# A change to a kernel

A Trainium2 kernel in raw Bass for eight cores. Each change is traced through the code before it is run; then its result is given, and at the end why.

## The inputs

From the reference program:

~~~python
D_MODEL = 1024
BATCH = 32
SEQ = 256
DEPTH = 1
DEC_BATCH = 4
DEC_SEQ = 2048
PAST_LEN = 256
GRID_W = 64
GLA_WIDTH = 512
GLA_HEADS = 4
GLA_DK = 64
GLA_DV = 128
QK_W = GLA_HEADS * GLA_DK
GLA_LOWRANK = 16
GLA_TAU = 16.0
GLA_CHUNK = 64
CONV_WIDTH = 512
CONV_K = 3
MIX_WIDTH = GLA_WIDTH + CONV_WIDTH
D_FF = 2816
N_MOD = 9
EPS = 1e-6
SPLITS = [QK_W, QK_W, GLA_WIDTH, GLA_WIDTH, GLA_LOWRANK, GLA_LOWRANK, CONV_WIDTH, CONV_WIDTH, CONV_WIDTH]
IN_COLS = sum(SPLITS)
SPLIT_IDX = list(np.cumsum(SPLITS)[:-1])
kernel_name = "hybrid_gla_shortconv_diffusion_step"
def setup_inputs(seed: int = 0) -> dict:
    key = jax.random.key(seed)
    ks = jax.random.split(key, 32)
    nrm = lambda i, shape, s: jax.random.normal(ks[i], shape, jnp.float32) * s
    gain = lambda i, shape: 1.0 + 0.05 * jax.random.normal(ks[i], shape, jnp.float32)
    return {
        "x_prompt": nrm(0, (BATCH, SEQ, D_MODEL), 1.0),
        "x_sample": nrm(1, (DEC_BATCH, DEC_SEQ, D_MODEL), 1.0),
        "state_gla": nrm(2, (DEC_BATCH, DEPTH, 2, GLA_HEADS, GLA_DK, GLA_DV), 0.5),
        "c": nrm(3, (DEC_BATCH, D_MODEL), 1.0),
        "c_ctx": nrm(4, (D_MODEL,), 1.0),
        "w_ada": nrm(5, (DEPTH, D_MODEL, N_MOD * D_MODEL), D_MODEL ** -0.5),
        "b_ada": nrm(6, (DEPTH, N_MOD * D_MODEL), 0.02),
        "norm_ffn1": gain(7, (DEPTH, D_MODEL)),
        "w1_ffn1": nrm(8, (DEPTH, D_MODEL, D_FF), D_MODEL ** -0.5),
        "w3_ffn1": nrm(9, (DEPTH, D_MODEL, D_FF), D_MODEL ** -0.5),
        "w2_ffn1": nrm(10, (DEPTH, D_FF, D_MODEL), D_FF ** -0.5),
        "norm_mix": gain(11, (DEPTH, D_MODEL)),
        "w_in": nrm(12, (DEPTH, D_MODEL, IN_COLS), D_MODEL ** -0.5),
        "w_decay": nrm(13, (DEPTH, 2, GLA_LOWRANK, QK_W), GLA_LOWRANK ** -0.5),
        "b_decay": nrm(14, (DEPTH, 2, QK_W), 0.1),
        "gla_norm": gain(15, (DEPTH, GLA_WIDTH)),
        "conv_w": nrm(16, (DEPTH, CONV_K, CONV_WIDTH), CONV_K ** -0.5),
        "w_out": nrm(17, (DEPTH, MIX_WIDTH, D_MODEL), MIX_WIDTH ** -0.5),
        "norm_ffn2": gain(18, (DEPTH, D_MODEL)),
        "w1_ffn2": nrm(19, (DEPTH, D_MODEL, D_FF), D_MODEL ** -0.5),
        "w3_ffn2": nrm(20, (DEPTH, D_MODEL, D_FF), D_MODEL ** -0.5),
        "w2_ffn2": nrm(21, (DEPTH, D_FF, D_MODEL), D_FF ** -0.5),
        "final_norm": gain(22, (D_MODEL,)),
    }
~~~

## The kernel

This version passes the check below. Parts that the changes do not touch are left out, as marked.

~~~python
import contextlib
from collections import deque, namedtuple
import numpy as np
import concourse.bass as bass
import concourse.mybir as mybir
from concourse.bass_utils import run_bass_kernel_spmd
F32 = mybir.dt.float32
BF16 = mybir.dt.bfloat16
AF = mybir.ActivationFunctionType
ALU = mybir.AluOpType
T = 2048
NB = 4
# ... lines 13 to 15 left out
KB = 1024
# ... lines 17 to 19 left out
SQ, TMP, RSTD = 180 * KB, 192 * KB, 196 * KB
# ... lines 21 to 25 left out
O_CT, O_OSB, O_RS, O_SQO = 180 * KB, 192 * KB, 196 * KB, 174 * KB
CVB = 2 * KB + 2304
O_WO = [152 * KB, 156 * KB, 120 * KB, 124 * KB]
CVR = [(120 + 2 * i) * KB for i in range(4)] + [(152 + 2 * i) * KB for i in range(4)]
G_TILE = 7 * KB
G_PART = {11: 0, 12: 1, 21: 2, 22: 3, "T1": 1, "T2": 4, "T3": 5, "T4": 6}
PROD = {1: ("A11", "B11"), 2: ("A12", "B21"), 3: ("S4", "B22"), 4: ("A22", "T4"), 5: ("S1", "T1"), 6: ("S2", "T2"), 7: ("S3", "T3")}
A_PART = {"A11": (0, 0), "A12": (0, 1), "A21": (1, 0), "A22": (1, 1)}
H_PART = {"B11": (0, 0), "B21": (4, 0), "B12": (0, 1), "B22": (4, 1)}
G_OF = {"B11": 11, "B21": 21, "B12": 12, "B22": 22}
Pair = namedtuple("Pair", "l hf i raw s g mp t")
Quad = namedtuple("Quad", "l hf ph q n raw s mp t")
Map = namedtuple("Map", "raw s g sil s5 w")
MAP1 = Map([138 * KB, 160 * KB, 152 * KB], [168 * KB, 182 * KB], 96 * KB, 190 * KB, 194 * KB, [176 * KB, 146 * KB])
MAP2 = Map([96 * KB, 104 * KB, 178 * KB], [162 * KB, 170 * KB], 112 * KB, 154 * KB, 158 * KB, [186 * KB, 192 * KB])
N_PAIRS = (5, 6)
SCAN = {0: list(range(16)), 1: list(range(15, -1, -1))}
ORD2 = [2, 3, 0, 1]
def tmp_off(i):
    return TMP + (2 * i if i < 2 else 2 * i - 8) * KB
def q_off(p, blk):
    return (112 if p == 0 else 160) * KB + blk * 2 * KB
def k_off(p, blk):
    if p == 0:
        return 144 * KB + blk * 2 * KB
    return (168 + blk * 2 if blk < 2 else 172 + blk * 2) * KB
def u_off(blk):
# ... lines 53 to 60 stand in the diff
        def dram(name, shape, kind="ExternalInput"):
            return nc.dram_tensor(name, shape, F32, kind=kind).ap()
        def sb(name, shape, dt):
            return es.enter_context(nc.sbuf_tensor("sb_" + name, shape, dt))
        self.x_d = dram("x", [NB, 128, 4096])
# ... lines 66 to 72 stand in the diff
        self.wqk_d = dram("w_qk", [4, 128, 1024])
        self.wv_d = dram("w_v", [128, 4096])
        self.wlr_d = dram("w_lr", [128, 256])
        self.wg_d = dram("w_g", [4, 128, 1024])
        self.wcv_d = dram("w_cv", [12, 128, 1024])
        self.wdec_d = dram("w_decay", [128, 512])
        self.wout_d = dram("w_out", [4, 128, 2048])
        self.xs_d = dram("xspill", [2, 128, 4096], kind="Internal")
        self.y_d = dram("y", [8, 128, T], kind="ExternalOutput")
        self.st_d = dram("st", [8, 2, 4, 64, 128], kind="ExternalOutput")
        self.arena = sb("arena", [128, 200 * KB // 2], BF16)
        self.vec = sb("vec", [128, 134], F32)
        self.modT = sb("modT", [128, 72], F32)
        self.der = sb("der", [128, 64], F32)
        self.identB = sb("identB", [128, 128], BF16)
        self.onesB = sb("onesB", [128, 128], BF16)
        self.maskFB = sb("mask", [128, 256], F32)
        self.s0sb = sb("s0sb", [128, 4, 128], F32)
        self.Wd = sb("Wd", [128, 4, 128], BF16)
        self.ea = sb("ea", [128, 2, 2, 16], F32)
        self.eaF = sb("eaF", [128, 2, 2, 16], F32)
        self.scB = sb("scB", [128, 8], BF16)
        self.warm = sb("warm", [128, 1], F32)
        self.rmask = sb("rmask", [128, 512], BF16)
        self.ps = es.enter_context(nc.psum_tensor("ps", [128, 8, 512], F32))
    def semaphore(self, name):
        if name not in self.sem:
            self.sem[name] = self.es.enter_context(self.nc.semaphore(name))
        return self.sem[name]
    def bf(self, off, n):
        return self.arena[:, off // 2: off // 2 + n]
    def f32(self, off, n):
        return self.arena[:, off // 2: off // 2 + 2 * n].bitcast(F32)
    def xv(self, kc, blk, n=1):
# ... lines 107 to 151 left out
class Queue:
    def __init__(self, chip, h, known, now):
        self.chip, self.h, self.known, self.now = chip, h, known, now
        self.count, self.passed = {}, {}
    def then_inc(self, ins, sem, *events):
        self.count[sem] = self.count.get(sem, 0) + 1
        ins.then_inc(self.chip.semaphore(sem), 1)
        for ev in events:
            self.now[ev] = (sem, self.count[sem])
    def dma_inc(self, ins, sem, *events):
        self.count[sem] = self.count.get(sem, 0) + 16
        ins.then_inc(self.chip.semaphore(sem), 16)
        for ev in events:
            self.now[ev] = (sem, self.count[sem])
    def wait_ge(self, *events):
        need = {}
        for ev in events:
            if ev is not None:
                sem, n = self.known.get(ev, ("start", 1))
                need[sem] = max(n, need.get(sem, 0))
        for sem, n in need.items():
            if n > self.passed.get(sem, 0):
                self.h.wait_ge(self.chip.semaphore(sem), n)
                self.passed[sem] = n
class Units(Queue):
    def __init__(self, chip, h, known, now):
        super().__init__(chip, h, known, now)
        self.x_at, self.h_at = {}, {}
        self.sqs, self.hb, self.rs = {}, [0, 1, 2, 3], {}
    def sq(self, nid, kc):
        off, n = self.sqs.get(nid, (SQ, 8))
        return self.chip.bf(off + kc % n * KB, 512)
    def rstd(self, nid):
# ... lines 185 to 194 stand in the diff
    copy_d = evict_d = load_w2t = down_plain = skip
    down_half = square_half = stats_half = root_half = final_half = skip
class Tensor(Units):
    def __init__(self, chip, h, known, now):
        super().__init__(chip, h, known, now)
        self.emptied = {}
    def mm(self, out, lhsT, rhs, start, stop, onto=False):
        return self.h.matmul(out, lhsT, rhs, start=start, stop=stop, skip_group_check=onto)
    def bank(self, b, by):
        self.wait_ge(self.emptied.get(b))
        self.emptied[b] = by
    def stats(self, nid, b, k0, n, last):
        c = self.chip
        if k0 == 0:
            self.bank(b, ("ln", nid))
        for kc in range(k0, k0 + n):
            self.wait_ge(("ones",), ("sq", nid, kc))
            ins = self.mm(c.ps[:, b, :], c.onesB[:], self.sq(nid, kc), kc == 0, kc == last)
        self.then_inc(ins, "pe_stats", ("stats", nid) if k0 + n == last + 1 else ("statg", nid, k0))
    def ada_mm(self, m, j, off, ready, opens, by):
        c = self.chip
        if opens:
            self.bank(6, by)
        self.wait_ge(ready, ("sc",))
        for h in range(2):
            ins = self.column(m * 8 + 2 * j + h, off + h * 2 * KB)
        self.then_inc(ins, "pe_ada", ("ada", m, j))
    def column(self, col, off):
        c = self.chip
        w3 = c.bf(off, 1024).rearrange("p (k f) -> p k f", f=128)
# ... lines 225 to 242 stand in the diff
            if b is None:
                continue
            w = c.bf(p.raw + q * 4 * KB, 2048).rearrange("p (k f) -> p k f", f=256)
            self.wait_ge(("raw",) + p[:3])
            if j == 0:
                self.bank(b, ("silu" if q == 0 else "gate", p[:3], part))
            for kc in (2 * j, 2 * j + 1):
                self.wait_ge(self.h_at[(kc, blk)])
                ins = self.mm(c.ps[:, b, :], w[:, kc, f * 128:(f + 1) * 128], c.hw(kc, blk), kc == 0, kc == 7)
            if j == 3:
                self.then_inc(ins, "pe_up", ("first", p[:3], part, q))
    def prod(self, p, j, m):
        c = self.chip
        x, y, v = 2 + m, m, 4 + m
        key = p[:3]
        a, b = PROD[j]
        if j == 1:
            self.wait_ge(("raw",) + key)
            self.bank(x, ("gate", key, 22) if m else ("silu", key, 22))
        elif j == 5:
            self.bank(v, ("gate", key, 12) if m else ("silu", key, 12))
            self.emptied[y] = ("gate", key, 21) if m else ("silu", key, 21)
        elif j == 6:
            self.wait_ge(("cx", key, 1, m))
        elif j == 2:
            self.wait_ge(("cx", key, 1, m))
# ... lines 269 to 278 left out
        for k in range(4):
# ... lines 280 to 286 left out
            ins = self.mm(c.ps[:, o, :], w[:, k, :], r, j in (1, 5) and k == 0, k == 3, j not in (1, 5))
        self.then_inc(ins, "pe_up", ("prod", key, j, m))
    def prod2(self, d, j):
# ... lines 290 to 294 left out
        if j == 1:
            self.wait_ge(("w2q",) + key)
            self.bank(x, ("ev", key, 7))
        elif j == 5:
            self.bank(v, ("ev", key, 3))
            self.emptied[y] = ("ev", key, 4)
# ... lines 301 to 315 left out
        for i in range(d.n):
# ... lines 317 to 319 left out
            ins = self.mm(c.ps[:, o, :], w[:, i, :], c.gt(d.mp.g + i * G_TILE, b if b[0] == "T" else G_OF[b]), j in (1, 5) and i == 0, i == d.n - 1, j not in (1, 5))
        self.then_inc(ins, "pe_down", ("prod2", key, j))
    def down_plain(self, l, hf, d, blk, t, w2, b):
        c = self.chip
        self.bank(b, ("xd", l, hf, d, blk))
        for i in range(12):
            self.wait_ge(("w2t", i), ("gate", (l, hf, 5 + i // 2), (11, 21, 12, 22)[t * 2 + i % 2]))
            ins = self.mm(c.ps[:, b, :], c.bf(w2[i], 1024)[:, d * 128:(d + 1) * 128],
                          c.gt(MAP2.g + i // 2 * G_TILE, (11, 21, 12, 22)[t * 2 + i % 2]), i == 0, i == 11)
        self.then_inc(ins, "pe_down", ("down", l, hf, d, blk))
    def down_half(self, d, blk, hf, w2, b):
        c = self.chip
        self.bank(b, ("xh", hf, d))
        for i in range(12):
            self.wait_ge(("gate", (1, 1, 5 + i // 2), (12, 22)[i % 2]))
            ins = self.mm(c.ps[:, b, 0:256], c.bf(w2[i], 1024)[:, d * 128:(d + 1) * 128],
                          c.gt(MAP2.g + i // 2 * G_TILE, (12, 22)[i % 2])[:, hf * 256:hf * 256 + 256], i == 0, i == 11)
        self.then_inc(ins, "pe_down", ("downh", hf, d))
    def stats_half(self, hf):
        c = self.chip
        b = 3 if hf else 7
        self.bank(b, ("lnh", hf))
        for d in range(8):
            self.wait_ge(("sqh", hf, d))
            ins = self.mm(c.ps[:, b, 0:256], c.onesB[:], c.bf(HT + hf * 4 * KB + d * 512, 256), d == 0, d == 7)
        self.then_inc(ins, "pe_stats", ("statsh", hf))
    def lr(self, blk, b):
        c = self.chip
        w3 = c.bf(O_WLR, 256).rearrange("p (k f) -> p k f", f=32)
        self.bank(b, ("lrc", blk))
        self.wait_ge(("wlr",))
        for kc in range(8):
            g = kc % 4
            self.wait_ge(self.h_at[(kc, blk)])
            ins = self.mm(c.ps[g * 32:(g + 1) * 32, b, :], w3[:, kc, :], c.hv(kc, blk), kc < 4, kc >= 4)
        self.then_inc(ins, "pe_proj", ("lr", blk))
    def v_unit(self, ch, b):
        c = self.chip
        blk, cc = ch // 4, ch % 4
        wv3 = c.bf(O_WV, 4096).rearrange("p (k f) -> p k f", f=512)
        self.bank(b, ("vc", ch))
        self.wait_ge(("wv",))
        for kc in range(8):
            ins = self.mm(c.ps[:, b, :], c.hv(kc, blk)[:, cc * 128:(cc + 1) * 128], wv3[:, kc, :], kc == 0, kc == 7)
        self.then_inc(ins, "pe_proj", ("v", ch))
    def ktok(self, p, blk, b):
        c = self.chip
        pb = c.ps[:, b, :].bitcast(BF16)
        self.bank(b, ("ktc", p, blk))
# ... lines 369 to 374 left out
    def decay(self, blk):
        c = self.chip
        self.wait_ge(("wd",), ("lrc", blk))
        for i in range(4):
            p, dr = i // 2, i % 2
            self.bank(4 + i, ("ux", blk, i))
            ins = self.mm(c.ps[:, 4 + i, :], c.Wd[:, dr * 2 + p, :], c.bf(O_LR + (blk % 2) * KB, 512), True, True)
            self.then_inc(ins, "pe_proj", ("dec", blk, i))
    def qk(self, p, w, blk):
# ... lines 384 to 386 left out
        self.bank(b, ("k" if w else "q", p, blk))
        self.wait_ge(("wqk", p * 2 + w))
        for kc in range(8):
            ins = self.mm(c.ps[:, b, :], w3[:, kc, :], c.hv(kc, blk), kc == 0, kc == 7)
        self.then_inc(ins, "pe_proj", ("qk", p, w, blk))
    def g_unit(self, hg, blk, b):
        c = self.chip
        w3 = c.bf(SQ + hg * 2 * KB, 1024).rearrange("p (k f) -> p k f", f=128)
        self.bank(b, ("sg", hg, blk))
        self.wait_ge(("wg", hg))
        for kc in range(8):
            ins = self.mm(c.ps[:, b, :], w3[:, kc, :], c.hv(kc, blk), kc == 0, kc == 7)
        self.then_inc(ins, "pe_proj", ("gp", hg, blk))
    def conv_mm(self, j, blk, part, b):
        c = self.chip
        w3 = c.bf(CVR[(j * 3 + part) % 8], 1024).rearrange("p (k f) -> p k f", f=128)
        self.bank(b, ("cv", j, blk, part))
        self.wait_ge(("wcv", j * 3 + part))
        for kc in range(8):
            ins = self.mm(c.ps[:, b, :], w3[:, kc, :], c.hv(kc, blk), kc == 0, kc == 7)
        self.then_inc(ins, "pe_proj", ("cvp", j, blk, part))
    def wout(self, blk, d, b):
        c = self.chip
        w3 = c.bf(O_WO[d // 2], 2048).rearrange("p (k f) -> p k f", f=256)
        self.bank(b, ("xw", d, blk))
        self.wait_ge(("wo", d // 2))
        for i, kk in enumerate((0, 1, 4, 5, 6, 7, 2, 3)):
            self.wait_ge(("mix", kk, blk))
            r = c.sgv(kk, blk) if kk < 4 else c.bf(cm_off(kk - 4, blk), 512)
            ins = self.mm(c.ps[:, b, :], w3[:, kk, (d % 2) * 128:(d % 2 + 1) * 128], r, i == 0, i == 7)
        self.then_inc(ins, "pe_wout", ("wout", blk, d))
    def state_mm(self, p, bi, dr, cs):
        c = self.chip
        b = 4 + bi % 4
        self.bank(b, ("W", p, bi, 3))
        for qq, ch in enumerate(cs):
            self.wait_ge(("ktc", p, ch // 4), ("vc", ch))
            for hh in range(2):
                ins = self.mm(c.ps[hh * 64:(hh + 1) * 64, b, qq * 128:(qq + 1) * 128],
# ... lines 426 to 428 left out
    def scores(self, p, ch):
        c = self.chip
        blk, cc = ch // 4, ch % 4
        o = (ch % 2) * 256
        if ch < 2:
            self.bank(4, None)
            self.bank(5, None)
# ... lines 436 to 438 left out
        for dr in range(2):
            for hh in range(2):
                ins = self.mm(c.ps[:, 4 + hh, o + dr * 128:o + (dr + 1) * 128], c.kview(p, dr, blk)[hh * 64:(hh + 1) * 64, cc * 128:(cc + 1) * 128],
                              c.qview(p, dr, blk)[hh * 64:(hh + 1) * 64, cc * 128:(cc + 1) * 128], True, True)
        self.then_inc(ins, "pe_score", ("score", p, ch))
        if ch >= 14:
            self.emptied[4] = self.emptied[5] = ("mask", p, 15)
    def pv_state(self, p, ch):
        c = self.chip
        blk, cc = ch // 4, ch % 4
        if cc == 0:
            for hh in range(2):
                self.bank(6 + hh, ("osb", p, blk, hh))
        for dr in range(2):
            self.wait_ge(("xp", p, dr, ch))
            for hh in range(2):
                self.mm(c.ps[:, 6 + hh, cc * 128:(cc + 1) * 128], c.xpv(dr, ch)[hh * 64:(hh + 1) * 64, :],
                        c.qview(p, dr, blk)[hh * 64:(hh + 1) * 64, cc * 128:(cc + 1) * 128], dr == 0 and ch % 2 == 0, False)
    def pv_local(self, p, ch):
# ... lines 458 to 460 left out
        for hh in range(2):
            vv = c.vview(ch)[:, (2 * p + hh) * 128:(2 * p + hh + 1) * 128]
            for dr in range(2):
                ins = self.mm(c.ps[:, 6 + hh, cc * 128:(cc + 1) * 128], vv, c.atv(ch)[:, hh * 256 + dr * 128:hh * 256 + (dr + 1) * 128],
                              False, dr == 1 and ch % 2 == 1)
        self.then_inc(ins, "pe_out", ("pv", p, ch))
    def onorm_b(self, p, blk, hh, b):
        c = self.chip
        self.bank(b, ("oln", p, blk, hh))
        self.wait_ge(("sqo", p, blk, hh))
        ins = self.mm(c.ps[:, b, :], c.onesB[:], c.bf(O_SQO + hh * KB, 512), True, True)
        self.then_inc(ins, "pe_stats", ("os", p, blk, hh))
class Scalar(Units):
# ... lines 474 to 480 left out
    def silu_c(self):
        c = self.chip
        self.wait_ge(("vec",))
        self.then_inc(self.act(c.scB[:], c.vcol(CC, 8), AF.Silu), "act_small", ("sc",))
# ... lines 485 to 506 left out
    def apply(self, nid, blk, kc, toff, gm, sh, mod, on_act, before, after):
        if on_act:
            c = self.chip
            self.wait_ge(("tmp", nid, kc), mod[0], mod[1], after)
            self.then_inc(self.act(c.hv(kc, self.hb[blk]), c.f32(toff, 512), AF.Identity, scale=c.dcol(gm + kc), bias=c.modT[:, sh * 8 + kc:sh * 8 + kc + 1]),
                          "act_h", ("h", nid, kc))
    def pre_h(self, j, kc, blk):
        c = self.chip
        if blk == 0:
            self.wait_ge(("pre", 0, kc), ("gm1", j), ("mod", 0, j))
            self.then_inc(self.act(c.hv(kc, 0), c.f32(48 * KB + kc * 2 * KB, 512), AF.Identity, scale=c.dcol(GM1 + kc), bias=c.modT[:, kc:kc + 1]),
                          "act_h", ("h", 0, kc))
    def first_silu(self, p, part, b, s, before):
        c = self.chip
        self.wait_ge(("first", p[:3], part, 0), before)
# ... lines 522 to 562 left out
    def ktok(self, p, blk, b):
        c = self.chip
        if p:
            self.wait_ge(("kt", p, blk), ("spill", 0))
            self.then_inc(self.act(c.bf(O_KT[p] + blk * 2 * KB, 1024), c.ps[:, b, :].bitcast(BF16), AF.Copy), "act_mix", ("ktc", p, blk))
    def decay(self, blk):
# ... lines 569 to 572 left out
        elif blk == 1:
            self.wait_ge(("spill", 1))
# ... lines 575 to 608 left out
    def state_step(self, p, bi, qq, dr, ch, was, n, n1, k, freed):
        c = self.chip
        before = ("pv", 0, ch) if p else ("spill", 1)
# ... lines 612 to 629 left out
class Vector(Units):
# ... lines 631 to 638 left out
    def consts(self):
        c = self.chip
        self.then_inc(self.h.memset(c.onesB[:], 1.0), "dve_const", ("ones",))
        self.then_inc(self.h.memset(c.rmask[:], 1.0), "dve_const", ("rmask1",))
        self.wait_ge(("rmask1",))
        self.then_inc(self.h.memset(c.rmask[:, 0:512:128], 0.0), "dve_const", ("rmask",))
    def neg_consts(self):
# ... lines 646 to 655 left out
    def pre_h(self, j, kc, blk):
        c = self.chip
        if blk == 1:
            self.wait_ge(("pre", 1, kc), ("gm1", j), ("mod", 0, j))
            self.then_inc(self.ts(c.hv(kc, 1), c.f32(32 * KB + kc * 2 * KB, 512), c.dcol(GM1 + kc), c.modT[:, kc:kc + 1], ALU.mult, ALU.add),
                          "dve_h", ("h", 1, kc))
    def apply(self, nid, blk, kc, toff, gm, sh, mod, on_act, before, after):
# ... lines 663 to 670 left out
    def ada_add(self, m, j, n, ready):
        c = self.chip
        c0 = m * 8 + 2 * j
        self.wait_ge(ready, ("vec",))
        ins = self.tt(c.modT[:, c0:c0 + 2 * n], c.ps[:, 6, c0:c0 + 2 * n], c.vcol(BA + c0, 2 * n), ALU.add)
        self.then_inc(ins, "dve_ada", *[("mod", m, j + i) for i in range(n)])
    def derive_gm1(self, j):
        c = self.chip
        self.wait_ge(("mod", 1, j))
        self.then_inc(self.stt(c.dcol(GM1 + 2 * j, 2), c.modT[:, 8 + 2 * j:10 + 2 * j], 1.0, c.vcol(N1 + 2 * j, 2), ALU.add, ALU.mult), "dve_ada", ("gm1", j))
    def derive(self, m):
        c = self.chip
        self.wait_ge(("mod", m, 3))
# ... lines 684 to 693 left out
        both = slice(0, 2)
# ... lines 695 to 749 left out
    def first_gate(self, p, part, b, s):
        c = self.chip
        self.wait_ge(("silu", p[:3], part), ("first", p[:3], part, 1))
# ... lines 753 to 774 left out
        dd, blk = 2 * d.q + a, d.t[t]
# ... lines 776 to 792 left out
    def ktok(self, p, blk, b):
        c = self.chip
        if not p:
            self.wait_ge(("kt", p, blk), ("spill", 0))
            self.then_inc(self.h.tensor_copy(out=c.bf(O_KT[p] + blk * 2 * KB, 1024), in_=c.ps[:, b, :].bitcast(BF16)), "dve_mix", ("ktc", p, blk))
    def scan(self, p, blk):
        c = self.chip
        for dr in range(2):
# ... lines 801 to 804 left out
            self.wait_ge(("rmask",), ("u", p, blk), ("k", p, blk - 2) if blk >= 2 else ("spill", 1) if blk else None)
            self.then_inc(self.h.tensor_tensor_scan(out=cc, data0=c.rmask[:], data1=u, initial=0.0, op0=ALU.mult, op1=ALU.add), "dve_mix", ("cs", p, dr, blk))
# ... lines 807 to 841 left out
    def wout(self, blk, d, b):
        c = self.chip
        self.wait_ge(("wout", blk, d), ("mod", 5, d // 2), self.x_at[(d, blk)])
        self.then_inc(self.stt(c.xv(d, blk), c.ps[:, b, :], c.modT[:, 40 + d:41 + d], c.xv(d, blk)), "dve_x", ("xw", d, blk))
    def state_step(self, p, bi, qq, dr, ch, was, n, n1, k, freed):
# ... lines 847 to 849 left out
        if was is None:
            self.wait_ge(("s0",), ("spill", 1))
            ins = self.tt(c.Wv(dr, n), c.s0sb[:, dr * 2 + p, :], pc, ALU.add)
        else:
            self.wait_ge(("Wv", p, dr, was), ("eaF", p))
            ins = self.stt(c.Wv(dr, n), c.Wv(dr, n1), c.eaF[:, p, dr, was:was + 1], pc)
        self.then_inc(ins, "dve_state", ("Wv", p, dr, ch), ("W", p, bi, qq))
    def mask(self, p, ch):
        c = self.chip
        o = (ch % 2) * 256
        self.wait_ge(("score", p, ch | 1), ("mask0",), ("pv", p, ch - 2) if ch >= 2 else ("pv", 0, 14 + ch) if p else ("spill", 1))
        self.then_inc(self.tt(c.atv(ch).rearrange("p (h f) -> p h f", f=256), c.ps[:, 4:6, o:o + 256],
                              c.maskFB[:].rearrange("p (o f) -> p o f", o=1).to_broadcast([128, 2, 256]), ALU.mult), "dve_mix", ("mask", p, ch))
    def onorm_a(self, p, blk, hh):
        c = self.chip
        hg = p * 2 + hh
        self.wait_ge(("pv", p, 4 * blk + 3), ("sqo", p, blk, hh), ("sg", hg, blk), ("mix", hg, blk - 1) if blk else ("mix", hh, 3) if p else None)
        self.then_inc(self.stt(c.f32(O_OSB + hh * 2 * KB, 512), c.ps[:, 6 + hh, :], c.vcol(GLN + hg), c.sgv(hg, blk), ALU.mult, ALU.mult),
                      "dve_mix", ("osb", p, blk, hh))
    def onorm_b(self, p, blk, hh, b):
        c = self.chip
        if p == 1 and blk == 3:
            self.wait_ge(("osb", p, blk, hh), ("ors", p, blk, hh))
            self.then_inc(self.tt(c.sgv(2 + hh, 3), c.f32(O_OSB + hh * 2 * KB, 512), c.f32(O_RS + hh * 2 * KB, 512), ALU.mult), "dve_mix", ("mix", 2 + hh, 3))
class Pool(Units):
    def load(self, out, in_, sem, *events):
        self.dma_inc(self.h.dma_start(out=out, in_=in_), sem, *events)
    def load_x(self, blk, q, *after):
        c = self.chip
        if q == "pool":
            for hf in range(2):
# ... lines 881 to 897 stand in the diff
        self.load(c.bf(p.raw, 4096), c.w13_d[p.l][p.i], "raw%d" % p.raw, ("raw",) + p[:3])
    def load_w2q(self, d, *after):
        c = self.chip
        self.wait_ge(*after)
        self.load(c.bf(d.raw, 512 * d.n), c.w2q_d[d.l][d.ph][d.q], "raw%d" % d.raw, ("w2q",) + d[:4])
    def load_w2t(self, i, off, *after):
        c = self.chip
        self.wait_ge(*after)
        self.load(c.bf(off, 1024), c.w2_d[(10 + i) * 128:(11 + i) * 128, :], "w2t%d" % off, ("w2t", i))
    def load_small(self):
        c = self.chip
        self.load(c.identB[:], c.cst_d[:, 0:128], "id", ("id",))
        self.load(c.Wd[:], c.wdec_d.rearrange("r (k f) -> r k f", f=128), "wd", ("wd",))
    def load_at(self, off, n, src, ev, *after):
        c = self.chip
        self.wait_ge(*after)
        self.load(c.bf(off, n), src, "r%d" % off, ev)
    def apply(self, nid, blk, kc, toff, gm, sh, mod, on_act, before, after):
        if not on_act:
            c = self.chip
            self.wait_ge(("tmp", nid, kc), mod[0], mod[1], after)
            ins = self.h.tensor_scalar(out=c.hv(kc, self.hb[blk]), in0=c.f32(toff, 512), scalar1=c.dcol(gm + kc), scalar2=c.modT[:, sh * 8 + kc:sh * 8 + kc + 1],
                                       op0=ALU.mult, op1=ALU.add)
            self.then_inc(ins, "pool_h", ("h", nid, kc))
    def scan(self, p, blk):
        c = self.chip
        eq = c.f32(u_off(blk) + p * 4 * KB, 1024)
# ... lines 925 to 940 left out
        ins = self.h.tensor_scalar(out=u4[:, :, 0:3, 65], in0=u4[:, :, 1:4, 1], scalar1=c.vcol(FL + 1), scalar2=None, op0=ALU.mult)
        self.then_inc(ins, "pool_mix", ("edge", j, blk))
    def state_step(self, p, bi, qq, dr, ch, was, n, n1, k, freed):
        c = self.chip
        if k is not None:
            self.wait_ge(("Wv", p, dr, ch), ("st", k - 4) if k >= 4 else ("spill", 1))
# ... lines 947 to 954 left out
class Sync(Units):
# ... lines 956 to 960 left out
    def load_vec(self):
        self.move(self.chip.vec[:], self.chip.vec_d, "vec", ("vec",))
    def load_x(self, blk, q, *after):
        c = self.chip
        if q == "sp":
            for hf in range(2):
                self.wait_ge(*after)
                self.move(c.f32(XT + blk * 16 * KB + hf * 8 * KB, 2048), c.x_d[blk, :, hf * 2048:(hf + 1) * 2048], "x%d_%d" % (blk, hf), ("x", blk, hf))
    def load_small(self):
# ... lines 970 to 972 left out
    def spill(self, blk):
        c = self.chip
        for hf in range(2):
            self.wait_ge(*[self.x_at[(kc, blk)] for kc in range(hf * 4, hf * 4 + 4)])
            self.move(c.xs_d[blk, :, hf * 2048:(hf + 1) * 2048], c.f32(XT + blk * 16 * KB + hf * 8 * KB, 2048), "spill%d" % blk, ("spill", blk))
    def reload(self, blk, *after):
        c = self.chip
        for hf in range(2):
            self.wait_ge(("spill", blk), *after)
            self.move(c.f32(XT + blk * 16 * KB + hf * 8 * KB, 2048), c.xs_d[blk, :, hf * 2048:(hf + 1) * 2048], "rl%d_%d" % (blk, hf), ("rl", blk, hf))
    def fetch(self, blk, *after):
        c = self.chip
        for hf in range(2):
            self.wait_ge(("spill", blk), *after)
# ... lines 987 to 1005 left out
class Walk:
# ... lines 1007 to 1032 left out
    def norm(self, blk, apply, squared, paired, root_after, bank=None):
        nid = self.nid
        self.nid += 1
        return self.norm_steps(nid, blk, apply, squared, paired, root_after, bank)
    def norm_steps(self, nid, blk, apply, squared, paired, root_after, bank):
# ... lines 1038 to 1048 left out
        else:
            last = 3 if paired else 7
            b = bank if bank is not None else self.rbank() if self.in_ring else 7
            u.stats(nid, b, 0, last + 1, last)
            yield True
            if apply is None:
                return
            u.root(nid, b, root_after)
            yield True
        for kc in range(8):
            apply(nid, blk, kc)
            yield True
    def modulate(self, gm, sh, mod, after, pool_only=False):
        u = self.u
        def apply(nid, blk, kc):
            t = self.tmps % (4 if self.wide else 2)
            self.tmps += 1
            on_act = not (pool_only or kc % 2 == 1)
            u.apply(nid, blk, kc, tmp_off(t), gm, sh, mod(kc), on_act, self.tmp_by.get(t), after)
            self.tmp_by[t] = u.h_at[(kc, blk)] = ("h", nid, kc)
        return apply
    def ffn1(self):
        u = self.u
        u.hb = [0, 1, 0, 1]
        self.strassen(MAP1)
        t = (0, 1)
        p0 = self.up_of(0, 0, 0, 0, t)
# ... lines 1076 to 1084 stand in the diff
            u.load_w13(self.up_of(0, 0, 0, i, t))
        for blk in range(NB):
            for kc in range(8):
                u.x_at[(kc, blk)] = ("x", blk, kc // 4)
        u.silu_c()
        for blk in t:
# ... lines 1091 to 1119 stand in the diff
        self.first_evict(p0, 22, 7, 0)
        u.t_sum(0, 0, t, 4, 1, None)
        for j in (3, 4):
            u.s_sum(p1, j, ("stats", 1))
        for j in (3, 1, 2, 4):
            u.g_sum(p0, j)
        self.y_by = [("gate", p0[:3], 22), ("silu", p0[:3], 21)]
        u.load_small()
        u.neg_consts()
        self.w_free = [(("stats", 1),), ()]
        u.load_w13(self.up_of(0, 0, 0, 3, t), ("first", p0[:3], 22, 1))
        a = self.panels((2, 3, 4), [(32 + 4 * i) * KB for i in range(8)], 4, {0: ("h", 1, 7), 4: ("h", 0, 7)}, {3: 3, 4: 2})
        next(a)
        self.pace = [self.of(a, 0, 0), self.of(a, 0, 0), self.of(a, 0, 1), self.of(a, 1, 1), self.of(a, 1, 1)]
        self.up_phase(0, 0, 0, t, 1)
        self.slow = {(q, 6): (a,) for q in range(4)}
        self.down_phase(0, 0, 0, t)
        c3, c2 = self.half_squares(2, 3, 7, 198 * KB, ("stats", 1)), self.half_squares(3, 2, 6, 198 * KB, ("stats", 2))
        self.pace = [self.of(a, 1, 1), ((a,), (c3,)), self.of(c3, 1, 1), self.of(c3, 1, 1), self.of(c2, 1, 1), self.of(c2, 1, 1)]
        last = self.up_phase(0, 0, 1, t)
        self.nid = 8
        self.later(None, self.next_half(0, {2: 3, 3: 2}, (2, 3), (3, 2), (6, 7), last, GM1, 0, lambda kc: (("gm1", kc // 2), ("mod", 0, kc // 2)), c2))
        self.slow = None
        self.down_phase(0, 0, 1, t)
        self.drain()
        for blk in t:
            u.spill(blk)
# ... lines 1147 to 1149 left out
        a = self.panels((5, 6, 7, 8), [4 * i * KB for i in range(4)], 4, {i: ("spill", 0) for i in range(4)}, {8: 0})
# ... lines 1151 to 1153 left out
        self.slow = {(0, 5): (r,), (1, 6): (a,), (2, 6): (a,), (3, 6): (a,)}
        self.down_phase(0, 1, 0, t)
        u.warm_silu()
        self.pace = [((a, c1), (a, c1)), ((a, c1), (a, c1)), ((a, c1), (a,)), self.of(a, 1, 1), self.of(a, 1, 0), ((), ())]
        self.g_by[5] = ("stats", 5)
        last = self.up_phase(0, 1, 1, t)
        for _ in a:
            pass
        for hf in range(2):
            for kc in range(4 * hf, 4 * hf + 4):
                u.x_at[(kc, 0)] = ("fe", 0, hf)
        u.hb = [0, 1, 2, 3]
        gmm = lambda kc: (("der", 4), ("mod", 3, kc // 2))
        self.later(None, self.next_half(0, {0: 4, 1: 5}, (0, 1), (5,), (7,), last, GMM, 3, gmm, (), False))
        self.last_squares = {2: 6, 3: 7}
        u.sqs[6], u.sqs[7] = (HT + 16 * KB, 8), (HT + 24 * KB, 8)
        self.slow = None
        self.last_up = last
        self.down_phase(0, 1, 1, t)
        self.last_squares = {}
        self.drain()
        u.load_at(O_WV, 4096, u.chip.wv_d, ("wv",), ("spill", 0), ("tmp", 4, 3))
        self.tmp_by = {i: ("h", 5, 7) for i in range(4)}
        self.in_ring = True
        for blk in t:
            nid = self.last_of[blk]
            self.later(blk, self.norm_steps(nid, blk, self.modulate(GMM, 3, gmm, ("prod", last, 4, 1), True), True, False, ("tmp", 5, 7), None))
# ... lines 1181 to 1186 stand in the diff
        self.u.first_silu(p, part, ba, s, self.sil_by[s])
        self.u.first_gate(p, part, bb, s)
        self.sil_by[s] = ("gate", p[:3], part)
    def panels(self, ms, offs, ahead, freed, then):
        u = self.u
        mods = [(m, j) for m in ms for j in range(4)]
        for n in range(ahead):
            u.load_ada(*mods[n], offs[n], freed[0] if n not in freed else freed[n], ("stats", 4) if ms[0] == 5 else None)
        yield True
        for n, (m, j) in enumerate(mods):
            u.ada_mm(m, j, offs[n % len(offs)], ("adap", m, j), j == 0, ("mod", m, 0))
            k = n + ahead
            if k < len(mods):
                u.load_ada(*mods[k], offs[k % len(offs)], ("ada",) + mods[k - len(offs)] if k >= len(offs) else freed[4])
            if j == 3:
                u.ada_add(m, 0, 4, ("ada", m, 3))
                if m in (2, 4, 7, 8):
                    u.derive(m)
                if m in then:
                    if then[m]:
                        u.load_x(then[m], "sp", ("ada", m, 3))
                    else:
                        u.fetch(0, ("ada", m, 3))
            yield True
    def half_squares(self, nid, blk, b, off, before):
        u = self.u
        u.sqs[nid] = (off, 2)
# ... lines 1214 to 1221 left out
    def one_root(self, nid, b, off):
        self.u.rs[nid] = off
# ... lines 1224 to 1243 left out
        for blk in range(NB):
# ... lines 1245 to 1264 left out
        for _, j, blk, b in due:
# ... lines 1266 to 1285 left out
    def load_cv(self, n):
        self.cv_loaded.add(n)
        after = ("cvp", (n - 8) // 3, NB - 1, (n - 8) % 3) if n >= 8 else ("pm", 0, 7) if n < 4 else ("qk", 1, 1, 3)
        self.u.load_at(CVR[n % 8], 1024, self.u.chip.wcv_d[n], ("wcv", n), after)
    def load_wo(self, i):
        after = (("cvp", 1, 3, 2), ("cvp", 2, 3, 1), ("cvp", 3, 3, 0), ("cvp", 3, 3, 2))[i]
        self.u.load_at(O_WO[i], 2048, self.u.chip.wout_d[i], ("wo", i), after)
# ... lines 1293 to 1304 left out
    def chain(self, p, rate, keep=8):
        u = self.u
        batches = [(dr, SCAN[dr][i:i + 4]) for i in range(0, 16, 4) for dr in (1, 0)]
        def step(bi, qq):
# ... lines 1309 to 1317 left out
            u.state_step(p, bi, qq, dr, ch, was, n, n1, k, self.w_by.get((dr, n), ()))
# ... lines 1319 to 1333 left out
    def core(self, p, rates, keep=8):
# ... lines 1335 to 1360 left out
    def mixer(self):
# ... lines 1362 to 1366 left out
        for blk in range(NB):
            self.need(blk)
            self.phase_a(blk)
            if blk == 1:
                self.drain()
                for i in range(4):
                    u.load_at(SQ + i * 2 * KB, 1024, u.chip.wg_d[i], ("wg", i), ("stats", self.nid - 1))
# ... lines 1374 to 1399 left out
    def ffn2(self):
        u = self.u
        u.reload(0, ("pm", 1, 7))
        u.reload(1, ("pv", 1, 15), ("sx", 31), *[("st", 28 + i) for i in range(4)])
        for blk in range(2):
# ... lines 1405 to 1409 left out
        for i, blk in enumerate(ORD2):
# ... lines 1411 to 1419 left out
            apply = self.modulate(GM2, 6, lambda kc: (("der", 7), ("mod", 6, kc // 2)), ("cvp", 3, 3, 2)) if blk >= 2 else None
# ... lines 1421 to 1436 left out
        self.later(None, self.next_half(1, nids, (0, 1), (nids[0], nids[1]), (6, 7), last, GM2, 6, lambda kc: (("der", 7), ("mod", 6, kc // 2)), ()))
# ... lines 1438 to 1472 left out
    def strassen(self, mp):
        self.mp, self.raws, self.sums = mp, list(mp.raw), list(mp.s)
# ... lines 1475 to 1489 left out
    def next_half(self, l, nids, t, roots, banks, last, gm, sh, mod, squares, sums=True):
# ... lines 1491 to 1497 left out
        for kc in range(8):
            for blk in t:
# ... lines 1500 to 1502 left out
                u.apply(nid, blk, kc, self.mp.sil + s * 2 * KB, gm, sh, mod(kc), True, self.sil_by[s], ("prod", last, 4, 1))
# ... lines 1504 to 1519 left out
    def pair_sums(self, p, before=None):
        for j in range(1, 5):
            self.u.s_sum(p, j, before or self.sfree.get(p.s))
# ... lines 1523 to 1527 left out
    def up_phase(self, l, hf, ph, t, first=0):
        u, n = self.u, N_PAIRS[ph]
        for i in range(first, n):
# ... lines 1531 to 1543 left out
            if self.w2_tail:
                for e in {0: (0, 1), 1: (2, 3), 2: (4, 5), n - 3: range(6, 10), n - 2: range(10, 12)}.get(i, ()):
                    u.load_w2t(e, self.w2_tail[e], ("prod", key, 4, 1))
            else:
                if i == first:
# ... lines 1549 to 1556 left out
    def load_next(self, l, hf, ph, t, i, after):
        u, n = self.u, N_PAIRS[ph]
        raw = self.raws[(n - 2 + i) % 3]
        if (l, hf, ph) == (0, 1, 1):
            if i == 0:
                for e in range(4):
                    u.load_at(O_WQK + e * 2 * KB, 1024, u.chip.wqk_d[e], ("wqk", e), after)
            return
        nt = t if ph == 0 else {(2, 3): (0, 1), (0, 1): (2, 3)}[t]
        u.load_w13(self.up_of(l, hf + ph, 1 - ph, i, nt)._replace(raw=raw), after)
# ... lines 1567 to 1616 left out
    def gate(self, p, part, i):
        s = self.sils % 2
        self.sils += 1
        self.u.gate(p, part, s, self.g_by.get(i))
# ... lines 1621 to 1625 left out
        dd, blk = 2 * d.q + a, d.t[t]
        u.x_at[(dd, blk)] = ("ev", d[:4], j)
        if blk in self.last_squares and j in (2, 7, 3, 4):
# ... lines 1629 to 1631 left out
    def beside(self, d, j):
        if self.slow is None:
            self.tick(1)
        else:
            self.steps(self.slow.get((d.q, j), ()))
# ... lines 1637 to 1639 left out
    def down_phase(self, l, hf, ph, t):
# ... lines 1641 to 1659 left out
        for q in range(4):
# ... lines 1661 to 1688 left out
            elif q == 1 and end:
                u.load_at(O_WLR, 256, u.chip.wlr_d, ("wlr",), ("prod2", d[:4], 4))
# ... lines 1691 to 1732 left out
        chip = Chip(nc, es)
# ... lines 1734 to 1743 left out
            @block.gpsimd
            def _(h):
                walk(Pool(chip, h, known, now))
            @block.sync
            def _(h):
                u = Sync(chip, h, known, now)
                walk(u)
                u.end()
    return nc, now
def build_program():
    _, known = program({})
    nc, _ = program(known)
    return nc
def _core_inputs(inp):
    f = lambda a: np.ascontiguousarray(np.asarray(a, dtype=np.float32))
    xp = f(inp["x_prompt"])
    xsm = f(inp["x_sample"])
    sg = f(inp["state_gla"])
    c = f(inp["c"])
    cctx = f(inp["c_ctx"])
    ident = np.eye(128, dtype=np.float32)
    s_i = np.arange(128)[:, None]
    t_i = np.arange(128)[None, :]
    cst = np.concatenate([ident, (s_i <= t_i).astype(np.float32), (s_i >= t_i).astype(np.float32)], axis=1)
    def panels(w, n):
        k, m = w.shape
# ... lines 1770 to 1776 stand in the diff
        for p in range(2):
            wdz[dr * 16:(dr + 1) * 16, dr * 2 + p] = wd[dr][:, p * 128:(p + 1) * 128]
    qk = panels(w_in[:, 0:512], 128)
# ... lines 1780 to 1786 stand in the diff
        "w_lr": panels(w_in[:, 1536:1568], 32)[0],
        "w_cv": np.ascontiguousarray(cvp[[x for j in range(4) for x in (4 + j, 8 + j, j)]]),
        "w_decay": np.ascontiguousarray(np.tile(wdz.reshape(32, 512), (4, 1))),
        "w_out": panels(f(inp["w_out"])[0], 256),
        "w2_ffn2": f(inp["w2_ffn2"])[0],
    }
    for l in ("ffn1", "ffn2"):
        shared["w13_" + l] = np.ascontiguousarray(np.concatenate([panels(f(inp[w + l])[0], 256) for w in ("w1_", "w3_")], axis=2))
        w2p = f(inp["w2_" + l])[0].reshape(11, 2, 128, 4, 2, 128).transpose(3, 2, 0, 1, 4, 5)
        shared["w2q0_" + l] = np.ascontiguousarray(w2p[:, :, :5].reshape(4, 128, 2560))
        shared["w2q1_" + l] = np.ascontiguousarray(w2p[:, :, 5:].reshape(4, 128, 3072))
    def x_panels(xc):
        return np.ascontiguousarray(xc.reshape(NB, 512, 8, 128).transpose(0, 3, 2, 1).reshape(NB, 128, 4096))
    rows = [f(inp["norm_ffn1"]).reshape(8, 128), f(inp["norm_mix"]).reshape(8, 128),
            f(inp["norm_ffn2"]).reshape(8, 128), f(inp["final_norm"]).reshape(8, 128),
            f(inp["gla_norm"]).reshape(4, 128), f(inp["conv_w"]).reshape(12, 128), f(inp["b_decay"]).reshape(4, 128)]
    b_ada = f(inp["b_ada"]).reshape(72, 128)
    maps = []
    for ci in range(8):
        m = dict(shared)
        if ci < 4:
            m["x"] = x_panels(xsm[ci])
            cv = c[ci]
            s0 = sg[ci, 0]
            fl = np.array([[1.0], [0.0]], np.float32)
        else:
            j = ci - 4
            m["x"] = x_panels(xp[8 * j:8 * j + 8].reshape(T, D))
            cv = cctx
            s0 = np.zeros((2, 4, 64, 128), np.float32)
            fl = np.array([[0.0], [1.0]], np.float32)
        m["s0"] = np.ascontiguousarray(s0.reshape(2, 2, 2, 64, 128).transpose(2, 3, 0, 1, 4).reshape(128, 4, 128))
        vec = np.concatenate([b_ada, cv.reshape(8, 128)] + rows + [np.broadcast_to(fl, (2, 128))], axis=0)
        m["vec"] = np.ascontiguousarray(vec.T)
# ... lines 1821 to 1823 left out
def kernel(**inputs):
# ... lines 1825 to 1828 left out
    res = run_bass_kernel_spmd(nc, maps, core_ids=list(range(8)))
    outs = res.results
    ys = [np.asarray(outs[ci]["y"], dtype=np.float32).reshape(D, T).T for ci in range(8)]
    y_sample = np.stack(ys[:4], axis=0)
    y_prompt = np.concatenate([ys[ci].reshape(8, 256, D) for ci in range(4, 8)], axis=0)
    st = np.concatenate([np.asarray(outs[ci]["st"], dtype=np.float32) for ci in range(4, 8)], axis=0)
    new_state = np.ascontiguousarray(st.reshape(32, 1, 2, 4, 64, 128))
    return (y_prompt, y_sample, new_state)
~~~

## The check

Each version is built for the chip and then run in the instruction-level simulator with its race detector on. The run must end, and the outputs must be finite and agree with the reference within bounds. A version can fail by a data race, a semaphore race, a deadlock, NaN or inf, wrong values, a read of memory that it has not written, or a refusal by the build. The simulator fills memory that was never written with NaN and refuses most reads of bytes that still belong to an earlier tile. The race detector takes semaphore waits and drains, with what follows from them, as order. Queue order serves between TensorE's matmuls and transposes, except in the row-tile case below; on another engine it does not order a compute instruction's write after an earlier compute instruction's read, whatever the distance. It also counts as data races, when nothing orders them, two engines on one PSUM bank and 32-partition quadrant, reads included; two matmuls from different row tiles of one tiling mode into one bank and quadrant; and two Pool instructions in which different Q7 cores both read or both write the same 16 partitions, the cores being counted from each operand's start partition. A wait on an engine's compute instruction covers its earlier compute instructions. Most reads of SBUF or PSUM bytes last written under another tensor's name are refused, padding included.

## Change 1, to the kernel above

~~~diff
--- before.py
+++ after.py
@@ -53,8 +53,6 @@
     return (128 if blk % 2 == 0 else 16) * KB
 def cm_off(j, blk):
     return (112 if blk < 2 else 144) * KB + j * 2 * KB + (blk % 2) * KB
-def panel_index(m, j):
-    return 2 * j + m if m < 2 else 8 + (m - 2) * 4 + j
 class Chip:
     def __init__(self, nc, es):
         self.nc, self.es, self.sem = nc, es, {}
@@ -66,7 +64,8 @@
         self.vec_d = dram("vec", [128, 134])
         self.cst_d = dram("cst", [128, 384])
         self.s0_d = dram("s0", [128, 4, 128])
-        self.wada_d = dram("w_ada", [72, 128, 1024])
+        self.wada0_d = dram("w_ada0", [4, 128, 4096])
+        self.wada_d = dram("w_ada", [28, 128, 2048])
         self.w13_d = [dram("w13_ffn1", [11, 128, 4096]), dram("w13_ffn2", [11, 128, 4096])]
         self.w2q_d = [[dram("w2q%d_ffn%d" % (ph, l + 1), [4, 128, 512 * N_PAIRS[ph]]) for ph in range(2)] for l in range(2)]
         self.w2_d = dram("w2_ffn2", [DFF, D])
@@ -185,10 +184,10 @@
         return self.chip.f32(self.rs.get(nid, RSTD + nid % 2 * 2 * KB), 512)
     def skip(self, *a, **k):
         return None
-    load_vec = load_x = load_ada0 = load_small = load_ada = load_col = load_at = skip
+    load_vec = load_x = load_ada0 = load_small = load_ada = load_at = skip
     consts = silu_c = square = stats = root = roots = skip
     pre = apply = final = warm_silu = ada_mm = ada_add = derive_gm1 = derive = pre_h = constant_mm = skip
-    first_mm = first_silu = first_gate = ada_col = neg_consts = spill = reload = fetch = skip
+    first_mm = first_silu = first_gate = neg_consts = spill = reload = fetch = skip
     lr = v_unit = ktok = decay = scan = qk = ea_f = g_unit = conv_begin = conv_mm = conv_u = conv_taps = wout = skip
     state_mm = state_step = scores = mask = pv_state = pv_local = onorm_a = onorm_b = skip
     load_w13 = load_w2q = prod = prod2 = copy_x = copy_s5 = silu = add_v = add_x = gate = g_sum = s_sum = s2_sum = t_sum = skip
@@ -225,18 +224,11 @@
         for kc in range(8):
             ins = self.mm(c.ps[:, 6, col:col + 1], w3[:, kc, :], c.scB[:, kc:kc + 1], kc == 0, kc == 7)
         return ins
-    def ada_col(self, m, k, off):
-        if k == 0:
-            self.bank(6, ("mod", m, 0))
-        self.wait_ge(("adac", m, k), ("sc",))
-        ins = self.column(m * 8 + k, off)
-        self.then_inc(ins, "pe_ada", ("adax", m, k), *[("ada", m, k // 2)] * (k % 2))
-    def constant_mm(self, n):
-        c = self.chip
-        self.bank(7, None)
-        self.wait_ge(("ones",), ("rmask",))
+    def constant_mm(self, n, b):
+        c = self.chip
+        self.wait_ge(("ones",), ("rmask",), self.emptied.get(b))
         for i in range(n):
-            self.mm(c.ps[:, 7, :], c.onesB[:], c.rmask[:], i == 0, i == n - 1)
+            self.mm(c.ps[:, b, :], c.onesB[:], c.rmask[:], i == 0, i == n - 1)
     def first_mm(self, p, part, j, f, blk, banks):
         c = self.chip
         for q, b in enumerate(banks):
@@ -881,17 +873,12 @@
                 self.load(c.f32(XT + blk * 16 * KB + hf * 8 * KB, 2048), c.x_d[blk, :, hf * 2048:(hf + 1) * 2048], "x%d_%d" % (blk, hf), ("x", blk, hf))
     def load_ada0(self, i):
         c = self.chip
-        off = 96 * KB + i * 4 * KB
-        self.load(c.bf(off, 2048).rearrange("p (a f) -> p a f", f=1024), c.wada_d[2 * i:2 * i + 2].rearrange("a p f -> p a f"), "r%d" % off, ("ada0", i))
+        off = 96 * KB + i * 8 * KB
+        self.load(c.bf(off, 4096), c.wada0_d[i], "r%d" % off, ("ada0", i))
     def load_ada(self, m, j, off, *after):
         c = self.chip
         self.wait_ge(*after)
-        i = 2 * panel_index(m, j)
-        self.load(c.bf(off, 2048).rearrange("p (a f) -> p a f", f=1024), c.wada_d[i:i + 2].rearrange("a p f -> p a f"), "r%d" % off, ("adap", m, j))
-    def load_col(self, m, k, off, *after):
-        c = self.chip
-        self.wait_ge(*after)
-        self.load(c.bf(off, 1024), c.wada_d[2 * panel_index(m, k // 2) + k % 2], "c%d" % off, ("adac", m, k))
+        self.load(c.bf(off, 2048), c.wada_d[(m - 2) * 4 + j], "r%d" % off, ("adap", m, j))
     def load_w13(self, p, *after):
         c = self.chip
         self.wait_ge(*after)
@@ -1076,9 +1063,9 @@
         u.load_vec()
         for blk in t:
             u.load_x(blk, "pool")
-        for i in range(8):
+        for i in range(4):
             u.load_ada0(i)
-            if i == 1:
+            if i == 0:
                 u.load_w13(p0)
         u.consts()
         for i in (1, 2):
@@ -1091,29 +1078,30 @@
             for _ in self.norm(blk, u.pre, False, False, None):
                 pass
         u.warm_silu()
-        first = [(11, 0, 0, 0, 2), (21, 1, 0, 1, 3), (12, 0, 1, 4, 5)]
+        first = [(11, 0, 2), (21, 1, 3), (12, 4, 5)]
+        self.first_columns(0)
+        u.constant_mm(20, 5)
         for j in range(4):
-            u.ada_mm(0, j, 96 * KB + 8 * j * KB, ("ada0", 2 * j), True, ("mod", 1, j))
-            u.ada_mm(1, j, 100 * KB + 8 * j * KB, ("ada0", 2 * j + 1), False, None)
-            for m in range(2):
-                u.ada_add(m, j, 1, ("ada", 1, j))
-            u.derive_gm1(j)
             for kc in (2 * j, 2 * j + 1):
                 for blk in t:
                     u.pre_h(j, kc, blk)
                     u.h_at[(kc, blk)] = ("h", blk, kc)
-            for part, f, blk, ba, bb in first:
-                u.first_mm(p0, part, j, f, blk, (ba, bb))
+            u.first_mm(p0, 11, j, 0, 0, (0, 2))
+            if j < 3:
+                u.constant_mm(8, 6)
+                self.first_columns(j + 1)
+            u.first_mm(p0, 21, j, 1, 0, (1, 3))
+            u.first_mm(p0, 12, j, 0, 1, (4, 5))
             u.first_mm(p0, 22, j, 1, 1, (7,))
             for e in (1,) if j < 2 else (2, 3, 4) if j == 2 else ():
                 u.t_sum(0, 0, t, e, j % 2, None)
         for j in range(4):
             u.first_mm(p0, 22, j, 1, 1, (None, 0))
         p1 = self.up_of(0, 0, 0, 1, t)
-        self.first_evict(p0, *first[0][::3], first[0][4])
-        self.first_evict(p0, *first[1][::3], first[1][4])
+        self.first_evict(p0, *first[0])
+        self.first_evict(p0, *first[1])
         u.s_sum(p1, 1, ("stats", 1))
-        self.first_evict(p0, *first[2][::3], first[2][4])
+        self.first_evict(p0, *first[2])
         u.t_sum(0, 0, t, 2, 1, None)
         u.s_sum(p1, 2, ("stats", 1))
         u.t_sum(0, 0, t, 3, 1, None)
@@ -1181,6 +1169,13 @@
         self.wide = True
     def of(self, gen, n, m):
         return (gen,) * n, (gen,) * m
+    def first_columns(self, j):
+        u = self.u
+        for m in range(2):
+            u.ada_mm(m, j, (96 + 8 * j + 4 * m) * KB, ("ada0", j), m == 0, ("mod", 1, j))
+        for m in range(2):
+            u.ada_add(m, j, 1, ("ada", 1, j))
+        u.derive_gm1(j)
     def first_evict(self, p, part, ba, bb):
         s = self.sils % 2
         self.sils += 1
@@ -1770,7 +1765,6 @@
         return np.ascontiguousarray(w.reshape(8, 128, m // n, n).transpose(2, 1, 0, 3).reshape(m // n, 128, 8 * n))
     w_in = f(inp["w_in"])[0]
     ada = panels(f(inp["w_ada"])[0], 128)
-    order = [m * 4 + j for j in range(4) for m in range(2)] + list(range(8, 36))
     wd = f(inp["w_decay"])[0]
     wdz = np.zeros((32, 4, 128), np.float32)
     for dr in range(2):
@@ -1780,7 +1774,8 @@
     cvp = panels(w_in[:, 1568:3104], 128)
     shared = {
         "cst": np.ascontiguousarray(cst),
-        "w_ada": np.ascontiguousarray(ada.reshape(36, 2, 128, 1024)[order].reshape(72, 128, 1024)),
+        "w_ada0": np.ascontiguousarray(ada[:16].reshape(2, 4, 2, 128, 1024).transpose(1, 3, 0, 2, 4).reshape(4, 128, 4096)),
+        "w_ada": np.ascontiguousarray(ada[16:].reshape(28, 2, 128, 1024).transpose(0, 2, 1, 3).reshape(28, 128, 2048)),
         "w_qk": np.ascontiguousarray(qk[[0, 2, 1, 3]]),
         "w_v": panels(w_in[:, 512:1024], 512)[0],
         "w_g": panels(w_in[:, 1024:1536], 128),
~~~

### Trace

Step 1. The diff, hunk by hunk.
- `panel_index` goes.
- DRAM `w_ada` [72,128,1024] becomes `w_ada0` [4,128,4096] plus `w_ada` [28,128,2048].
- `load_col` and `ada_col` leave the skip lists.
- Tensor loses `ada_col`. `constant_mm(n)` on bank 7 becomes `constant_mm(n, b)`.
- Pool: `load_ada0` loads 8 KB into 96 KB + 8i, `load_ada` indexes `(m - 2) * 4 + j`, and `load_col` goes.
- `ffn1`: four loads replace eight, and p0's load follows i == 0.
- `ffn1` start: `first_columns(0)`, 20 constant matmuls in bank 5, then per j 8 constant matmuls in bank 6 and the columns of j + 1 between the parts. The tuples of `first` shrink.
- New Walk method `first_columns`.
- Host: `order` goes, and two arrays are packed.

Step 2. Do the new host arrays put the same bytes at the same places? `ada` is [72,128,1024], and panel m*8+2j+a holds column block a of (m, j). `ada[:16].reshape(2, 4, 2, 128, 1024)` has axes m, j, a, p, f, and `transpose(1, 3, 0, 2, 4)` gives j, p, m, a, f. So row p of entry j holds, in elements, m*2048 + a*1024 + f. In SBUF as BF16, m starts at byte 4096m and a at 2048a. `ada_mm` gets `(96 + 8 * j + 4 * m) * KB` and adds `h * 2 * KB`. For j=0, m=1, h=1 that is 102 KB, which is element 3072 of the tile at 96 KB: m=1, a=1. For j=3, m=1, h=1 it is 126 KB, ending at 128 KB. The four tiles span 96 to 128 KB, as the eight did, so the footprint is unchanged.

Step 3. The rest: `ada[16:].reshape(28, 2, 128, 1024).transpose(0, 2, 1, 3)` gives entry i, row p, then a*1024+f. Panel (m, j, a) is at m*8+2j+a-16 = 2*((m-2)*4+j)+a, so entry (m-2)*4+j. The printed `panels` calls use m in (2,3,4) and (5,6,7,8): lowest index 0, middle (5,0) = 12, highest (8,3) = 27 of 28. The load writes `c.bf(off, 2048)` from a [128,2048] source, so shapes match. A casting F32 to BF16 DMA stays on `nc.gpsimd`, where the Trainium skill's DMA page puts casts.

Step 4. Semaphores of the loads. The names are "r%d" % off, with off at 96, 104, 112, 120 KB, a subset of the old names, and counts accumulate in `Queue.count`. Events are now ("ada0", 0..3), and the printed waits ask for ("ada0", j), j in 0..3. An event never produced would fall to `("start", 1)` and hang, but no printed line asks for ("ada0", 4) or above.

Step 5. Removed names. No printed line calls `load_col`, `ada_col` or `panel_index`, or calls `constant_mm` with one argument; the start of `ffn1` is fully shown. Lines such as 1038 to 1048 are left out and cannot be checked. `constant_mm` stays in the skip list, so the other four queues ignore it.

Step 6. Bank 5. `u.constant_mm(20, 5)` waits ("ones",) and ("rmask",), both DVE memsets in `consts`, so its operands are written. `self.emptied.get(5)` is None here, and `wait_ge` skips None. Does `first_mm(p0, 12, 0, 0, 1, (4, 5))` then need a wait? `bank(5, ...)` finds None, and no engine but TensorE has touched bank 5. The page on PSUM says matmuls start and complete in program order, and all these use full rows of the array, so no two row tiles meet. The first real matmul has start at kc == 0 and overwrites. The constant group is closed by stop at i == 19.

Step 7. Bank 6 is the suspicious one: `constant_mm(8, 6)` overwrites all 512 columns, among them the columns DVE reads. Trip j=0: `ada_mm(0, 0, ..., True, ("mod", 1, 0))` ran `self.emptied[6] = ("mod", 1, 0)`; m=1 passes opens False and leaves it. The constants then wait on ("mod", 1, 0), the increment on the second `ada_add`. Is the read by the first `ada_add` covered too? It is earlier on DVE, and a wait on an engine's compute instruction covers its earlier compute instructions. Both reads precede the write.

Step 8. Next, `first_columns(1)`: `bank(6, ("mod", 1, 1))` waits the already passed ("mod", 1, 0), and its columns follow the constants on TensorE. Each column begins with start at kc == 0, so the ones-sums in columns 2, 3, 10, 11 are overwritten. DVE reads only c0:c0+2 after ("ada", 1, 1), an increment on the last column matmul, later than every constant; so no two engines hold the bank. Trips j=1 and j=2 repeat this with ("mod", 1, 1) and ("mod", 1, 2). At j=3 `if j < 3` skips both, and emptied[6] is ("mod", 1, 3), which the m=2 panels wait on. Those read only columns 16 and up, written by their own matmuls. Destroyed columns of m 0 and 1 are already in `modT`.

Step 9. Can the new interleaving deadlock? On trip j DVE runs `pre_h` for block 1 (needs gm1 j), then `ada_add` of j+1, which needs TensorE's columns of j+1. Those sit behind `first_mm(11, j)`, which needs block 0's h from ScalarE (gm1 j, mod 0 j), and behind constants needing mod 1 j. All come from earlier DVE instructions. TensorE's part 12 then needs block 1's h, already ahead on DVE. Nothing in the chain points forward. At j=0, gm1 0 comes from `first_columns(0)` before the loop.

Step 10. Argument lists. Old `first[0][::3], first[0][4]` gave 11, 0, 2; 21, 1, 3; 12, 4, 5. The new tuples are the same. The explicit calls keep f and blk: 11 is (0,0), 21 is (1,0), 12 is (0,1), 22 is (1,1). The groups in banks 0 to 5 and 7 stay open across trips, but no constant matmul enters those banks once they are open, so `first_mm` clearing cannot reach them.

Step 11. The 96 KB region is also `MAP1.g`. A gate write there must follow the column reads. `first_gate` waits ("first", key, part, 1), raised at j == 3, and the last column reads are issued within trip j = 2, earlier on TensorE. The reuse is therefore ordered. `t_sum`'s body is not printed; its calls come later relative to the columns than before.

Step 12. Weighing: every printed place closes. The riskiest new access is the constant write over bank 6 between DVE reads, closed by `self.emptied.get(b)` resolving to ("mod", 1, j). What remains is a one-argument caller or a stale name in unseen lines. The forecast is that the version should pass.

Verdict before the run: it passes the check (chance of passing: 88 in 100).

### Result

The version passed the check. It also gave the right result on a Trainium2 chip.

## Why change 1 passed

A near version failed with a data race:

~~~text
PsumBankConflict: PSUM bank conflict (core 0): DVE READ(ps) and the earlier PE WRITE(ps) both use PSUM bank 6, partitions 0-31, and nothing orders them: the earlier instruction is PE instruction #68 and engine DVE is only synchronized with PE instructions through #48.
Prior Instruction I-134 :  PE Matmult out=[dt.float32@ps_set+3200:[[4096, 128], [1, 384]]] in=[dt.bfloat16@sb_rmask_set+128:[[512, 128], [1, 384]], dt.bfloat16@sb_onesB_set:[[128, 128], [1, 128]]] start_tensor_calc=False stop_tensor_calc=True tile_size=(128, 128) tile_position=(0, 0) 
[cut]
~~~

From that version to this one:

~~~diff
--- before.py
+++ after.py
@@ -225,9 +225,9 @@
             ins = self.mm(c.ps[:, 6, col:col + 1], w3[:, kc, :], c.scB[:, kc:kc + 1], kc == 0, kc == 7)
         return ins
-    def constant_mm(self, n):
-        c = self.chip
-        self.wait_ge(("ones",), ("rmask",))
+    def constant_mm(self, n, b):
+        c = self.chip
+        self.wait_ge(("ones",), ("rmask",), self.emptied.get(b))
         for i in range(n):
-            self.mm(c.ps[:, 6, 128:512], c.onesB[:], c.rmask[:, 128:512], i == 0, i == n - 1)
+            self.mm(c.ps[:, b, :], c.onesB[:], c.rmask[:], i == 0, i == n - 1)
     def first_mm(self, p, part, j, f, blk, banks):
         c = self.chip
@@ -1081,5 +1081,5 @@
         first = [(11, 0, 2), (21, 1, 3), (12, 4, 5)]
         self.first_columns(0)
-        u.constant_mm(20)
+        u.constant_mm(20, 5)
         for j in range(4):
             for kc in (2 * j, 2 * j + 1):
@@ -1089,5 +1089,5 @@
             u.first_mm(p0, 11, j, 0, 0, (0, 2))
             if j < 3:
-                u.constant_mm(8)
+                u.constant_mm(8, 6)
                 self.first_columns(j + 1)
             u.first_mm(p0, 21, j, 1, 0, (1, 3))
~~~

The easiest place to break is PSUM bank 6 during DVE's `ada_add` reads. The skill's PSUM page decides it: a VectorE read and a TensorE write in one bank and quadrant collide even on disjoint columns, so each filler matmul needs another bank or a semaphore order against the reads.

The near version's `u.constant_mm(20)` wrote `c.ps[:, 6, 128:512]` straight after `self.first_columns(0)`, waiting only on the two memsets. Its message fits: offset 3200 is 6*512+128, with 384 columns. Two `stats` groups of 8 and four columns of 8 make 48 matmuls, and 20 fillers end at 68. The read is therefore likely an `ada_add` of j = 0, released by `("ada", 1, 0)` and synchronized through #48; the printed part of the message does not name the DVE instruction.

Here `u.constant_mm(20, 5)` moves that burst to bank 5, which DVE does not read then. The burst of 8 stays in bank 6, where `self.emptied.get(b)` waits on `("mod", 1, j)`, the second of the two `ada_add` increments. That burst is also ordered by a chain: `first_mm` for part 11 waits on h, whose `pre_h` waits on `("gm1", j)`. Whether the chain alone would satisfy the detector was not run.

The trace in hindsight. The forecast was right. Step 7 decided bank 6, by tying `("mod", 1, j)` to both DVE reads; step 6 decided bank 5. Step 8's columns 2, 3, 10, 11 and step 3's indices 0, 12, 27 recount correctly. Step 5 and the end of step 11 rested partly on left-out lines: an unseen caller, and the body of `t_sum`. The pass settles the doubts there as far as the build and the simulator check them; the chip run separately gave the right result. The printed part of the message names no second fault. Step 4's remark that an event never produced would hang on `("start", 1)` was not tested: no printed line shows whether that semaphore is ever raised.

To carry over. When filler matmuls are added around column results in PSUM, check each burst's whole bank, not its columns, against pending VectorE reads: it needs another bank or a semaphore order against the reads, such as a wait on the last read.
